# Weight-split pipeline: residual half built by a negated copy and an accumulating DMA, with the staging slots and look-ahead rebalanced

A Trainium2 kernel in Tile, reviewed for correctness before it was run.

## The reference

~~~python
import math
import jax, jax.numpy as jnp
from jax import lax
import numpy as np
D_MODEL = 1024
BATCH = 1
SEQ = 512
DEPTH = 2
DEC_BATCH = 8
DEC_SEQ = 1
PAST_LEN = 256
PAGE_SIZE = 128
D_MIX = D_MODEL
D_BR = D_MIX // 4
HD = 64
H_A = D_BR // HD
H_B = D_BR // HD
H_C = D_BR // HD
CHUNK_A = 64
LB_FLOOR = 1e-30
LORA_W = 32
LORA_A = 32
RWKV_GN_EPS = 64e-5
C_CONFIGS = ((128, 1), (512, 4), (2048, 16))
C_WIN_MAX = 2048
Q_BLOCK = 128
MASK_VALUE = -1e30
ROPE_THETA = 10000.0
POOL_WINDOWS = (2, 4, 8, 16)
POOL_MAX = 16
D_POOL_G = D_BR // len(POOL_WINDOWS)
EPS = 1e-6
A_W = 4 * D_BR
B_SHIFT_W = 3 * D_BR + LORA_W + LORA_A
B_W = B_SHIFT_W + D_BR
C_W = 4 * D_BR
D_W = 2 * D_BR
D_IN = A_W + B_W + C_W + D_W
kernel_name = "hymba_hgrn2_rwkv7_dilated_pool_decoder_step"
F32 = jnp.float32
def rms_norm(x, g, eps=EPS):
    xf = x.astype(F32)
    y = xf * lax.rsqrt(jnp.mean(xf * xf, axis=-1, keepdims=True) + eps)
    return (y * g.astype(F32)).astype(x.dtype)
def rope(x, pos):
    half = x.shape[-1] // 2
    inv_freq = jnp.float32(ROPE_THETA) ** (-jnp.arange(half, dtype=F32) / half)
    ang = pos.astype(F32)[:, None] * inv_freq[None, :]
    cos = jnp.cos(ang)[None, :, None, :]
    sin = jnp.sin(ang)[None, :, None, :]
    xf = x.astype(F32)
    x1, x2 = xf[..., :half], xf[..., half:]
    return jnp.concatenate([x1 * cos - x2 * sin, x2 * cos + x1 * sin], axis=-1).astype(x.dtype)
def hgrn2_scan(q, logf, k, v, s0):
    B, T, H, DK = q.shape
    C = math.gcd(T, CHUNK_A)
    n = T // C
    def to_chunks(a):
        return a.reshape(B, n, C, H, a.shape[-1]).transpose(1, 0, 3, 2, 4)
    xs = tuple(to_chunks(a) for a in (q, logf, k, v))
    causal = jnp.tril(jnp.ones((C, C), dtype=bool))[:, :, None]
    def step(s, inp):
        qb, gb, kb, vb = inp
        G = jnp.cumsum(gb, axis=2)
        o_inter = jnp.einsum('bhtk,bhkv->bhtv', qb * jnp.exp(G), s)
        diff = G[:, :, :, None, :] - G[:, :, None, :, :]
        decay = jnp.where(causal, jnp.exp(jnp.where(causal, diff, 0.0)), 0.0)
        att = jnp.einsum('bhtk,bhsk,bhtsk->bhts', qb, kb, decay)
        o_intra = jnp.einsum('bhts,bhsv->bhtv', att, vb)
        G_last = G[:, :, -1:, :]
        s_new = jnp.exp(G_last[:, :, 0, :])[..., None] * s + jnp.einsum(
            'bhsk,bhsv->bhkv', kb * jnp.exp(G_last - G), vb)
        return s_new, o_inter + o_intra
    s_fin, o = lax.scan(step, s0, xs)
    o = o.transpose(1, 0, 3, 2, 4).reshape(B, T, H, v.shape[-1])
    return o, s_fin
def rwkv7_scan(r, logw, k, v, a_vec, b_vec, s0):
    def step(s, inp):
        rt, wt, kt, vt, at, bt = inp
        sa = jnp.einsum('bhij,bhj->bhi', s, at)
        s = (s * jnp.exp(wt)[:, :, None, :] + sa[..., None] * bt[:, :, None, :]
             + vt[..., None] * kt[:, :, None, :])
        return s, jnp.einsum('bhij,bhj->bhi', s, rt)
    xs = tuple(jnp.moveaxis(a, 1, 0) for a in (r, logw, k, v, a_vec, b_vec))
    s_fin, y = lax.scan(step, s0, xs)
    return jnp.moveaxis(y, 0, 1), s_fin
def dilated_attention(q, k_ext, v_ext):
    B, T, H, Dh = q.shape
    P = k_ext.shape[1] - T
    QB = math.gcd(T, Q_BLOCK)
    nb = T // QB
    scale = Dh ** -0.5
    q_blocks = q.reshape(B, nb, QB, H, Dh).transpose(1, 0, 2, 3, 4)
    def block(args):
        qblk, bi = args
        e = P + bi * QB + jnp.arange(QB)
        outs, lses = [], []
        for (w, d) in C_CONFIGS:
            j = jnp.arange(w // d + 1)
            idx = e[:, None] - j[None, :] * d
            valid = idx >= 0
            idxc = jnp.maximum(idx, 0)
            kg = k_ext[:, idxc]
            vg = v_ext[:, idxc]
            s = jnp.einsum('bqhd,bqnhd->bhqn', qblk, kg, preferred_element_type=F32) * scale
            s = jnp.where(valid[None, None], s, MASK_VALUE)
            m = jnp.max(s, axis=-1, keepdims=True)
            p = jnp.exp(s - m)
            den = jnp.sum(p, axis=-1)
            o = jnp.einsum('bhqn,bqnhd->bhqd', p, vg.astype(F32)) / den[..., None]
            outs.append(o)
            lses.append(m[..., 0] + jnp.log(den))
        wts = jax.nn.softmax(jnp.stack(lses, axis=0), axis=0)
        o = jnp.sum(wts[..., None] * jnp.stack(outs, axis=0), axis=0)
        return o.transpose(0, 2, 1, 3)
    out = lax.map(block, (q_blocks, jnp.arange(nb)))
    return out.transpose(1, 0, 2, 3, 4).reshape(B, T, H, Dh).astype(q.dtype)
def multiscale_pool(u_ext, pos0, T):
    P = u_ext.shape[1] - T
    cs = jnp.cumsum(jnp.pad(u_ext.astype(F32), ((0, 0), (POOL_MAX, 0), (0, 0))), axis=1)
    e = P + jnp.arange(T)
    pos = pos0 + e
    hi = cs[:, POOL_MAX + e]
    outs = []
    for g, w in enumerate(POOL_WINDOWS):
        sl = slice(g * D_POOL_G, (g + 1) * D_POOL_G)
        s = hi[..., sl] - cs[:, POOL_MAX + e - w, sl]
        cnt = jnp.minimum(w, pos + 1).astype(F32)
        outs.append(s / cnt[None, :, None])
    return jnp.concatenate(outs, axis=-1) - u_ext[:, P:].astype(F32)
def mixer_hgrn2(pa, s0, lb, onorm_g):
    B, T, _ = pa.shape
    q, fl, i, g = jnp.split(pa.astype(F32), 4, axis=-1)
    q = jax.nn.silu(q)
    logf = jnp.logaddexp(jax.nn.log_sigmoid(fl),
                         jnp.log(jnp.maximum(lb, LB_FLOOR)) + jax.nn.log_sigmoid(-fl))
    k = jnp.exp(jnp.log1p(-lb) + jax.nn.log_sigmoid(-fl))
    heads = lambda a: a.reshape(B, T, H_A, HD)
    o, s_fin = hgrn2_scan(heads(q), heads(logf), heads(k), heads(i), s0.astype(F32))
    o = rms_norm(o, onorm_g.reshape(H_A, HD)).reshape(B, T, D_BR)
    return o * jax.nn.silu(g), s_fin
def mixer_rwkv7(pb, shift0, s0, mu, w0, w2, a0, a2, k_k, k_a, r_k, gn_w, gn_b):
    B, T, _ = pb.shape
    pbf = pb.astype(F32)
    xs, g = pbf[..., :B_SHIFT_W], pbf[..., B_SHIFT_W:]
    prev = jnp.concatenate([shift0[:, None, :].astype(F32), xs[:, :-1]], axis=1)
    xm = xs + (prev - xs) * mu
    r, k, v, xw, xa = jnp.split(xm, [D_BR, 2 * D_BR, 3 * D_BR, 3 * D_BR + LORA_W], axis=-1)
    w = -jax.nn.softplus(-(w0 + jnp.tanh(xw) @ w2)) - 0.5
    logw = -jnp.exp(w)
    a = jax.nn.sigmoid(a0 + xa @ a2)
    heads = lambda t: t.reshape(B, T, H_B, HD)
    kk = heads(k * k_k)
    kk = kk / jnp.maximum(jnp.sqrt(jnp.sum(kk * kk, axis=-1, keepdims=True)), 1e-12)
    k = k * (1.0 + (a - 1.0) * k_a)
    rh, kh, vh, ah = heads(r), heads(k), heads(v), heads(a)
    y, s_fin = rwkv7_scan(rh, heads(logw), kh, vh, -kk, kk * ah, s0.astype(F32))
    mean = jnp.mean(y, axis=-1, keepdims=True)
    var = jnp.mean(jnp.square(y - mean), axis=-1, keepdims=True)
    y = ((y - mean) * lax.rsqrt(var + RWKV_GN_EPS)).reshape(B, T, D_BR) * gn_w + gn_b
    bonus = jnp.sum(rh * kh * r_k.reshape(H_B, HD), axis=-1, keepdims=True) * vh
    out = (y + bonus.reshape(B, T, D_BR)) * jax.nn.silu(g)
    return out, s_fin, xs[:, -1]
def mixer_dilated(pc, kbuf, vbuf, pos, qn_g, kn_g):
    B, T, _ = pc.shape
    q, k, v, g = jnp.split(pc, 4, axis=-1)
    heads = lambda t: t.reshape(B, T, H_C, HD)
    q = rope(rms_norm(heads(q), qn_g), pos)
    k = rope(rms_norm(heads(k), kn_g), pos)
    v = heads(v)
    k_ext = jnp.concatenate([kbuf.astype(k.dtype), k], axis=1)
    v_ext = jnp.concatenate([vbuf.astype(v.dtype), v], axis=1)
    o = dilated_attention(q, k_ext, v_ext).reshape(B, T, D_BR)
    return o.astype(F32) * jax.nn.silu(g.astype(F32)), k, v
def mixer_pool(pd, pbuf, t0, w_pool, p_scale):
    B, T, _ = pd.shape
    u, g = jnp.split(pd, 2, axis=-1)
    u_ext = jnp.concatenate([pbuf.astype(u.dtype), u], axis=1)
    pooled = multiscale_pool(u_ext, t0 - pbuf.shape[1], T)
    mixed = jnp.einsum('btgc,gcd->btgd', pooled.reshape(B, T, len(POOL_WINDOWS), D_POOL_G),
                       w_pool.astype(F32)).reshape(B, T, D_BR) * p_scale
    return mixed * jax.nn.silu(g.astype(F32)), u
def run_group(x, c, t0, sA, sBw, sBs, ck, cv, cd,
              ada_w, ada_b, norm_g, w_in, w_out, a_lb_logits, a_onorm_g,
              b_mu, b_w0, b_w2, b_a0, b_a2, b_k_k, b_k_a, b_r_k, b_gn_w, b_gn_b,
              c_qnorm_g, c_knorm_g, d_w_pool, d_scale):
    B, T, _ = x.shape
    pos = t0 + jnp.arange(T)
    lb_sm = jax.nn.softmax(a_lb_logits.astype(F32), axis=0)
    lower_bounds = jnp.cumsum(lb_sm, axis=0) - lb_sm[0:1]
    c_keep = min(C_WIN_MAX, T)
    d_keep = min(POOL_MAX - 1, T)
    nA, nBw, nBs, nK, nV, nD = [], [], [], [], [], []
    for l in range(DEPTH):
        mod = jax.nn.silu(c) @ ada_w[l] + ada_b[l]
        shift, scale, gate = jnp.split(mod, 3, axis=-1)
        h = rms_norm(x, norm_g[l]) * (1.0 + scale[:, None, :]) + shift[:, None, :]
        proj = h @ w_in[l]
        pa, pb, pc, pd = jnp.split(proj, [A_W, A_W + B_W, A_W + B_W + C_W], axis=-1)
        oA, sA_new = mixer_hgrn2(pa, sA[l], lower_bounds[l], a_onorm_g[l])
        oB, sBw_new, sBs_new = mixer_rwkv7(pb, sBs[l], sBw[l], b_mu[l], b_w0[l], b_w2[l], b_a0[l],
                                           b_a2[l], b_k_k[l], b_k_a[l], b_r_k[l], b_gn_w[l], b_gn_b[l])
        oC, k_new, v_new = mixer_dilated(pc, ck[l], cv[l], pos, c_qnorm_g[l], c_knorm_g[l])
        oD, u_new = mixer_pool(pd, cd[l], t0, d_w_pool[l], d_scale[l])
        mix = jnp.concatenate([oA, oB, oC, oD], axis=-1).astype(x.dtype)
        x = x + gate[:, None, :] * (mix @ w_out[l])
        nA.append(sA_new.astype(sA.dtype))
        nBw.append(sBw_new.astype(sBw.dtype))
        nBs.append(sBs_new.astype(sBs.dtype))
        nK.append(k_new[:, T - c_keep:].astype(ck.dtype))
        nV.append(v_new[:, T - c_keep:].astype(cv.dtype))
        nD.append(u_new[:, T - d_keep:].astype(cd.dtype))
    return (x, jnp.stack(nA), jnp.stack(nBw), jnp.stack(nBs),
            jnp.stack(nK), jnp.stack(nV), jnp.stack(nD))
def setup_inputs(seed: int = 0) -> dict:
    key = jax.random.key(seed)
    ks = jax.random.split(key, 40)
    nrm = lambda k, s, sc=1.0: sc * jax.random.normal(k, s, dtype=F32)
    c_buf = min(C_WIN_MAX, PAST_LEN)
    return {
        "x_prompt": nrm(ks[0], (BATCH, SEQ, D_MODEL)),
        "x_sample": nrm(ks[1], (DEC_BATCH, DEC_SEQ, D_MODEL)),
        "state_A": nrm(ks[2], (DEPTH, DEC_BATCH, H_A, HD, HD), 0.3),
        "state_B_wkv": nrm(ks[3], (DEPTH, DEC_BATCH, H_B, HD, HD), 0.3),
        "state_B_shift": nrm(ks[4], (DEPTH, DEC_BATCH, B_SHIFT_W)),
        "cache_C_k": nrm(ks[5], (DEPTH, DEC_BATCH, c_buf, H_C, HD)),
        "cache_C_v": nrm(ks[6], (DEPTH, DEC_BATCH, c_buf, H_C, HD)),
        "cache_D_pool": nrm(ks[7], (DEPTH, DEC_BATCH, POOL_MAX - 1, D_BR)),
        "c_prompt": nrm(ks[8], (BATCH, D_MODEL)),
        "c_sample": nrm(ks[9], (DEC_BATCH, D_MODEL)),
        "ada_w": nrm(ks[10], (DEPTH, D_MODEL, 3 * D_MODEL), D_MODEL ** -0.5),
        "ada_b": nrm(ks[11], (DEPTH, 3 * D_MODEL), 0.02),
        "norm_g": 1.0 + nrm(ks[12], (DEPTH, D_MODEL), 0.02),
        "w_in": nrm(ks[13], (DEPTH, D_MODEL, D_IN), D_MODEL ** -0.5),
        "w_out": nrm(ks[14], (DEPTH, D_MIX, D_MODEL), D_MIX ** -0.5),
        "a_lb_logits": nrm(ks[15], (DEPTH, D_BR), 0.5),
        "a_onorm_g": 1.0 + nrm(ks[16], (DEPTH, D_BR), 0.02),
        "b_mu": jax.random.uniform(ks[17], (DEPTH, B_SHIFT_W), dtype=F32),
        "b_w0": jax.random.uniform(ks[18], (DEPTH, D_BR), dtype=F32, minval=-4.0, maxval=1.0),
        "b_w2": nrm(ks[19], (DEPTH, LORA_W, D_BR), 0.1),
        "b_a0": nrm(ks[20], (DEPTH, D_BR), 0.1),
        "b_a2": nrm(ks[21], (DEPTH, LORA_A, D_BR), 0.1),
        "b_k_k": 0.85 + nrm(ks[22], (DEPTH, D_BR), 0.05),
        "b_k_a": 1.0 + nrm(ks[23], (DEPTH, D_BR), 0.05),
        "b_r_k": nrm(ks[24], (DEPTH, D_BR), 0.1),
        "b_gn_w": 1.0 + nrm(ks[25], (DEPTH, D_BR), 0.02),
        "b_gn_b": nrm(ks[26], (DEPTH, D_BR), 0.02),
        "c_qnorm_g": 1.0 + nrm(ks[27], (DEPTH, HD), 0.02),
        "c_knorm_g": 1.0 + nrm(ks[28], (DEPTH, HD), 0.02),
        "d_w_pool": nrm(ks[29], (DEPTH, len(POOL_WINDOWS), D_POOL_G, D_POOL_G), D_POOL_G ** -0.5),
        "d_scale": 1.0 + nrm(ks[30], (DEPTH, D_BR), 0.1),
    }
def reference(x_prompt, x_sample, state_A, state_B_wkv, state_B_shift, cache_C_k, cache_C_v,
              cache_D_pool, c_prompt, c_sample, ada_w, ada_b, norm_g, w_in, w_out,
              a_lb_logits, a_onorm_g, b_mu, b_w0, b_w2, b_a0, b_a2, b_k_k, b_k_a, b_r_k,
              b_gn_w, b_gn_b, c_qnorm_g, c_knorm_g, d_w_pool, d_scale):
    weights = (ada_w, ada_b, norm_g, w_in, w_out, a_lb_logits, a_onorm_g,
               b_mu, b_w0, b_w2, b_a0, b_a2, b_k_k, b_k_a, b_r_k, b_gn_w, b_gn_b,
               c_qnorm_g, c_knorm_g, d_w_pool, d_scale)
    B = x_prompt.shape[0]
    p_sA = jnp.zeros((DEPTH, B, H_A, HD, HD), state_A.dtype)
    p_sBw = jnp.zeros((DEPTH, B, H_B, HD, HD), state_B_wkv.dtype)
    p_sBs = jnp.zeros((DEPTH, B, B_SHIFT_W), state_B_shift.dtype)
    p_ck = jnp.zeros((DEPTH, B, 0, H_C, HD), cache_C_k.dtype)
    p_cv = jnp.zeros((DEPTH, B, 0, H_C, HD), cache_C_v.dtype)
    p_cd = jnp.zeros((DEPTH, B, 0, D_BR), cache_D_pool.dtype)
    y_prompt, pA, pBw, pBs, pK, pV, pD = run_group(
        x_prompt, c_prompt, 0, p_sA, p_sBw, p_sBs, p_ck, p_cv, p_cd, *weights)
    y_sample, sA, sBw, sBs, sK, sV, sD = run_group(
        x_sample, c_sample, PAST_LEN, state_A, state_B_wkv, state_B_shift,
        cache_C_k, cache_C_v, cache_D_pool, *weights)
    return (y_prompt, y_sample, pA, sA, pBw, sBw, pBs, sBs, pK, sK, pV, sV, pD, sD)
_first_inputs = setup_inputs
def setup_inputs(seed=0):
    import zlib
    import numpy as np
    out = dict(_first_inputs(seed))
    spreads = {}
    factors = {}
    for name, (base, spread) in spreads.items():
        noise = np.random.default_rng([zlib.crc32(name.encode()), seed]).standard_normal(out[name].shape)
        drawn = base * np.exp(spread * noise) if base else spread * noise
        out[name] = __import__('jax').numpy.asarray(drawn.astype(out[name].dtype))
    for name, factor in factors.items():
        out[name] = (out[name] * factor).astype(out[name].dtype)
    return out
_narrow_inputs = setup_inputs
def setup_inputs(seed=0):
    out = dict(_narrow_inputs(seed))
    wider = {'a_onorm_g': 10.52, 'b_gn_w': 10.1, 'b_gn_b': 10.03, 'c_qnorm_g': 12.0, 'c_knorm_g': 3.18}
    for name, times in wider.items():
        mean = out[name].mean()
        out[name] = (mean + times * (out[name] - mean)).astype(out[name].dtype)
    return out
_drawn_inputs = setup_inputs
def setup_inputs(seed=0):
    import zlib
    import numpy as np
    out = dict(_drawn_inputs(seed))
    spreads = {}
    factors = {'c_qnorm_g': 5.113}
    for name, (base, spread) in spreads.items():
        noise = np.random.default_rng([zlib.crc32(name.encode()), seed]).standard_normal(out[name].shape)
        drawn = base * np.exp(spread * noise) if base else spread * noise
        out[name] = __import__('jax').numpy.asarray(drawn.astype(out[name].dtype))
    for name, factor in factors.items():
        out[name] = (out[name] * factor).astype(out[name].dtype)
    return out
~~~

## The kernel before

This version passed the check below.

Parts that the change does not touch are left out, as marked.

~~~python
import itertools
import math
from contextlib import ExitStack
import numpy as np
import concourse.bass as bass
import concourse.tile as tile
from concourse import mybir
from concourse._compat import with_exitstack
F32 = mybir.dt.float32
F32R = mybir.dt.float32r
I32 = mybir.dt.int32
U8 = mybir.dt.uint8
AF = mybir.ActivationFunctionType
ALU = mybir.AluOpType
AX = mybir.AxisListType
PSUM = bass.MemoryType.PSUM
DEPTH = 2
DM = 1024
TP = 512
NB = 8
NT = TP + NB
HALF = ((0, 256), (256, 520))
EPS = 1e-6
GN_EPS = 64e-5
LB_FLOOR = 1e-30
DECAY = math.exp(-0.5)
NEG = -1e30
NOLD = 32
NREC = 128
NKEY = NREC + NOLD
FW = NT + 8
FBUFS = {"f": 23, "mix": 3, "h": 10, "big": 4, "wraw": 6, "wpart": 3}
RATIO = 1.11
LAT = 1.3
SPLIT = 7
FIRST = (2, 3)
MIX = "ABCD"
PCOL = {}
_n = 0
for _name, _w in (("ada_b", 24), ("norm_g", 8), ("lb0", 2), ("lb1", 2), ("onorm", 2), ("mu", 7),
                  ("w0", 2), ("a0", 2), ("k_k", 2), ("k_a", 2), ("r_k", 2), ("gn_w", 2), ("gn_b", 2),
                  ("qn", 1), ("kn", 1), ("ds", 2)):
    PCOL[_name] = (_n, _n + _w)
    _n += _w
NPAR = _n
TILES = [("wa", 1792, 64)]
for _nm, _c in (("bv", 1536), ("br", 1024), ("bk", 1280), ("af", 256), ("aq", 0), ("ai", 512), ("ck", 2368),
                ("dg", 3392), ("ag", 768), ("cq", 2112), ("cv", 2624), ("bg", 1856), ("cg", 2880), ("du", 3136)):
    TILES += [(_nm + "0", _c, 128), (_nm + "1", _c + 128, 128)]
def host_constants():
    c = {}
    f = np.float32
    idx = np.arange(128)
    c["ident"] = np.eye(128, dtype=f)
    c["blk"] = (idx[:, None] // 64 == idx[None, :] // 64).astype(f)
    c["ones"] = np.ones((128, 128), f)
    s = idx % 64
    t = np.arange(64)
    mright = np.zeros((128, 6, 32), np.int32)
    for i in range(6):
        b = 1 << i
        m = (s[:, None] // (2 * b) == t[None, :] // (2 * b)) & (s[:, None] // b % 2 == 0) & (t[None, :] // b % 2 == 1)
        mright[:, i] = m[:, t // b % 2 == 1]
    c["mright"] = mright
    u, w = idx[:, None] % 32, np.arange(32)[None, :]
    m16 = np.zeros((128, 2, 32), np.int32)
    m16[:, 0] = (u < 16) & (w >= 16)
    m16[:, 1] = (u >= 16) & (w < 16)
    c["m16"] = m16
    c["half"] = (idx[:, None] // 16 % 2 == np.arange(2)[None, :]).astype(f)
    eye = (s[:, None] == t[None, :]).astype(f)
    c["eye64"] = eye
    mb = np.zeros((128, 2, 64), f)
    mb[:, 0] = s[:, None] < t[None, :]
    mb[:, 1] = s[:, None] <= t[None, :]
    c["mb"] = mb
    seg = np.ones((128, TP), f)
    seg[:, ::64] = 0.0
    c["seg"] = seg
    scale = 64 ** -0.5
    d = 128 * 3 + (np.arange(128)[:, None]) - np.arange(512)[None, :]
    mult = (((d >= 0) & (d <= 128)).astype(np.int64) + ((d >= 0) & (d % 4 == 0) & (d <= 512))
            + ((d >= 0) & (d % 16 == 0)))
    c["atab"] = np.where(mult > 0, np.log(np.maximum(mult, 1)) / scale, NEG).astype(f)
    ds = np.concatenate([256 - np.arange(128, 256), 256 - 4 * np.arange(32), [0]])
    mult = ((ds <= 128).astype(np.int64) + (ds % 4 == 0) + (ds % 16 == 0))
    c["stab"] = np.tile((np.log(mult) / scale).astype(f)[None, :], (128, 1))
    half = 32
    inv = np.power(f(10000.0), (-np.arange(half, dtype=f) / f(half)).astype(f)).astype(f)
    pos = np.concatenate([np.arange(TP), np.full(NB, 256)]).astype(f)
    ang = (pos[:, None] * inv[None, :]).astype(f)
    cos, sin = np.cos(ang).astype(f).T, np.sin(ang).astype(f).T
    c["rope"] = np.stack([np.tile(np.concatenate([cos, cos], 0), (2, 1)),
                          np.tile(np.concatenate([-sin, sin], 0), (2, 1))], 1)
    win = np.repeat(np.array([[2, 8], [4, 16]]), 64, axis=0)
    c["pinv"] = (1.0 / win).astype(f)
    pc = np.zeros((128, 2, 16), f)
    for j in range(2):
        pc[:, j] = win[:, j:j + 1] / np.minimum(win[:, j:j + 1], np.arange(16)[None, :] + 1)
    c["pcor"] = pc
    hm, hs = np.zeros((128, 128), f), np.zeros((128, 16), f)
    for b in range(8):
        for h in range(4):
            i = 32 * (b // 2) + 4 * (b % 2) + h
            hm[i, 64 * (h % 2):64 * (h % 2) + 64] = 1.0
            hs[i, (h // 2) * 8 + b] = 1.0
    c["hm"], c["hs"] = hm, hs
    return c
CONST_SHAPES = {k: (v.shape, v.dtype) for k, v in host_constants().items()}
class Flow:
    def __init__(self, ratio):
        self.t = 0.0
        self.done = set()
        self.streams = []
        self.pj, self.pj_wait = None, None
        self.debt = 0.0
        self.ratio = ratio
    def add(self, gen, prio=0):
        self.streams.append([prio, 0.0, None, gen, True])
        self.streams.sort(key=lambda e: e[0])
    def _step_pj(self):
        try:
            c = next(self.pj)
        except StopIteration:
            self.pj = None
            return
        if isinstance(c, str):
            self.pj_wait = c
            return
        self.t += c
        self.debt -= c
    def _ready(self, e):
        return (e[2] is None or e[2] in self.done) and e[1] <= self.t
    def _step(self, e):
        try:
            r = next(e[3])
        except StopIteration:
            self.streams.remove(e)
            return
        if isinstance(r, str):
            e[2] = r
            return
        e[2] = None
        cost, lat = r[0:2]
        e[4] = len(r) == 2
        self.t += cost
        e[1] = self.t + lat * LAT
        self.debt = max(self.debt, -2000.0) + cost * self.ratio
    def run(self):
        while self.pj is not None or self.streams:
            pj = self.pj is not None and (self.pj_wait is None or self.pj_wait in self.done)
            if pj and self.debt > 0:
                self._step_pj()
                continue
            ready = [e for e in self.streams if self._ready(e)]
            e = next((e for e in ready if not e[4]), ready[0] if ready else None)
            if e is not None:
                self._step(e)
            elif pj:
                self._step_pj()
            else:
                free = [e for e in self.streams if e[2] is None or e[2] in self.done]
                assert free, [e[2] for e in self.streams]
                self.t = min(e[1] for e in free)
@with_exitstack
def trunk(ctx: ExitStack, tc: tile.TileContext, I, O):
    nc = tc.nc
    V, A, G, PE = nc.vector, nc.scalar, nc.gpsimd, nc.tensor
    cst = ctx.enter_context(tc.tile_pool(name="cst", bufs=1))
    sb = ctx.enter_context(tc.tile_pool(name="sb", bufs=1))
    ps = ctx.enter_context(tc.tile_pool(name="ps", bufs=1, space=PSUM))
    dram = ctx.enter_context(tc.tile_pool(name="dram", bufs=1, space=bass.MemoryType.DRAM))
    def stile(shape, tag, bufs, dt=F32, name=None):
        return sb.tile(shape, dt, tag=tag, name=name or tag, bufs=bufs)
    def fmw(name):
        return sb.tile([128, 2, FW], F32, tag="f", name=name, bufs=FBUFS["f"])
    def fm(name):
        return fmw(name)[:, :, 0:NT]
    def f1k(name):
        return fmw(name).rearrange("p a b -> p (a b)")[:, 0:1024]
    def f1kr(name):
        return stile([128, 2, FW], "f", FBUFS["f"], F32R, name).rearrange("p a b -> p (a b)")[:, 0:1024]
    def big_t(name):
        return sb.tile([128, 1024], F32, tag="big", name=name, bufs=FBUFS["big"])
    def fmix(name):
        return sb.tile([128, 2, NT], F32, tag="mix", name=name, bufs=FBUFS["mix"])
    def half_t(name):
        return sb.tile([128, NT], F32, tag="h", name=name, bufs=FBUFS["h"])
    def h512(name):
        return half_t(name)[:, 0:512]
    def mm_ps(name):
        return ps.tile([128, 512], F32, tag="mm", name=name, bufs=4)
    def sm_ps(name):
        return ps.tile([128, 512], F32, tag="sm", name=name, bufs=1)
    def pj_ps(name):
        return ps.tile([128, 264], F32, tag="pj", name=name, bufs=3)
    def tt(out, a, b, op, eng=V):
        return eng.tensor_tensor(out=out, in0=a, in1=b, op=op)
    def mul(out, a, b, eng=V):
        return tt(out, a, b, ALU.mult, eng)
    def add(out, a, b, eng=V):
        return tt(out, a, b, ALU.add, eng)
    def sub(out, a, b, eng=V):
        return tt(out, a, b, ALU.subtract, eng)
    def ts(out, a, s1, op0, s2=None, op1=None, eng=V):
        if op1 is None:
            return eng.tensor_scalar(out=out, in0=a, scalar1=s1, scalar2=None, op0=op0)
        return eng.tensor_scalar(out=out, in0=a, scalar1=s1, scalar2=s2, op0=op0, op1=op1)
    def stt(out, a, s, b, op0, op1):
        return V.scalar_tensor_tensor(out=out, in0=a, scalar=s, in1=b, op0=op0, op1=op1)
    def act(out, a, func, bias=0.0, scale=1.0, acc=None):
        kw = {} if acc is None else {"accum_out": acc}
        return A.activation(out, a, func, bias=bias, scale=scale, **kw)
    def copy(out, a):
        return A.activation(out, a, AF.Copy)
    def logistic(t):
        act(t, t, AF.Ln, bias=1.0)
        act(t, t, AF.Exp, scale=-1.0)
    def mm(out, lhsT, rhs, start=True, stop=True):
        return PE.matmul(out, lhsT, rhs, start=start, stop=stop)
    def bc(ap, shape):
        return ap.to_broadcast(shape)
    load = nc.sync.dma_start
    def load_x(src):
        xs = [fm(f"x{i}") for i in range(4)]
        for i in range(4):
            load(xs[i], src[:, 2 * i:2 * i + 2, :])
        return xs
    C = {}
    def load_const(name):
        shape, dt = CONST_SHAPES[name]
        if dt == np.int32:
            w = h512("wide")[:, 0:int(np.prod(shape[1:]))].bitcast(I32)
            load(w, I["c_" + name].rearrange("p a b -> p (a b)"))
            t = cst.tile(list(shape), U8, tag="c_" + name, name="c_" + name)
            V.tensor_copy(t.rearrange("p a b -> p (a b)"), w)
        else:
            t = cst.tile(list(shape), F32, tag="c_" + name, name="c_" + name)
            load(t, I["c_" + name])
        C[name] = t
    sc = cst.tile([128, 8, 32], F32, name="sc")
    load(sc, I["cT"])
    x = load_x(I["x"])
    par = cst.tile([128, DEPTH, NPAR], F32, name="par")
    nc.scalar.dma_start(par, I["par"])
    for name in ("ident", "ones"):
        load_const(name)
    ident, ones = C["ident"], C["ones"]
    PR, SM = slice(0, 512), slice(512, 520)
    ROWS = (slice(0, 64), slice(64, 128))
    Q4 = [slice(32 * i, 32 * i + 32) for i in range(4)]
    def P(l, name, j=0, n=1):
        a, _ = PCOL[name]
        return par[:, l, a + j:a + j + n]
    eps_t = cst.tile([128, 4], F32, name="eps_t")
    V.memset(eps_t[:, 0:1], EPS)
    V.memset(eps_t[:, 1:2], GN_EPS)
    V.memset(eps_t[:, 2:3], 10.0 * math.log(2.0))
    EPS_AP, GN_AP, KK_AP = eps_t[:, 0:1], eps_t[:, 1:2], eps_t[:, 2:3]
    sg_c = h512("sg_c")[:, 0:256].rearrange("p (k b) -> p k b", k=8)
    act(sg_c, sc, AF.Exp, scale=-1.0)
    logistic(sg_c)
    mul(sc, sc, sg_c)
    lbm = cst.tile([128, DEPTH, 2], F32, name="lbm")
    omlb = cst.tile([128, DEPTH, 2], F32, name="omlb")
    omka = cst.tile([128, DEPTH, 2], F32, name="omka")
    nwa0 = cst.tile([128, DEPTH, 4], F32, name="nwa0")
    def small_params():
        lt = cst.tile([128, 8, 2], F32, name="lt")
        l0, l1 = P(0, "lb0", 0, 2), P(0, "lb1", 0, 2)
        tt(lt[:, 0], l0, l1, ALU.max)
        sub(lt[:, 1], l0, lt[:, 0])
        sub(lt[:, 2], l1, lt[:, 0])
        act(lt[:, 1:3], lt[:, 1:3], AF.Exp)
        add(lt[:, 3], lt[:, 1], lt[:, 2])
        V.reciprocal(lt[:, 4], lt[:, 3])
        mul(lt[:, 5], lt[:, 1], lt[:, 4])
        mul(lt[:, 6], lt[:, 2], lt[:, 4])
        sub(lbm[:, 0], lt[:, 5], lt[:, 5])
        add(lt[:, 7], lt[:, 5], lt[:, 6])
        sub(lbm[:, 1], lt[:, 7], lt[:, 5])
        ts(omlb, lbm, -1.0, ALU.mult, 1.0, ALU.add)
        ts(lbm, lbm, LB_FLOOR, ALU.max)
        for l in range(DEPTH):
            ts(omka[:, l], P(l, "k_a", 0, 2), -1.0, ALU.mult, 1.0, ALU.add)
            ts(nwa0[:, l, 0:2], P(l, "w0", 0, 2), -1.0, ALU.mult)
            ts(nwa0[:, l, 2:4], P(l, "a0", 0, 2), -1.0, ALU.mult)
    modA, modS, modG = {}, {}, {}
    def ada_part(l, f0, nf, spare=0, ahead=1, pin=False):
        gates = nf == 8
        def pinned(ins):
            return tc.keep_in_program_order(ins) if pin else ins
        c0, width = (2048, 1024) if gates else (256 * f0, 256 * nf)
        nk = 2 if nf == 1 else 1
        W, kp = width * nk // 4, 1024 // width
        pt = (pj_ps if kp > 1 else sm_ps if l and gates else mm_ps)("ada")[:, 0:W]
        ws = []
        for i in range(8 // kp + ahead):
            if i < 8 // kp:
                w = (f1k if i < spare else big_t)("adaw")
                w = w.rearrange("p (k n) -> p k n", k=kp)
                load(w, I["ada_w"][l, :, i * kp:(i + 1) * kp, c0:c0 + width])
                ws.append(w)
            if i < ahead:
                if i == ahead - 1:
                    yield 0.0, 0.0
                continue
            for k in range((i - ahead) * kp, (i - ahead + 1) * kp):
                for g in range(4 // nk):
                    r4 = Q4[nk * g + k % nk]
                    mm(pt[r4, :], sc[:, k, :], ws[i - ahead][:, k % kp, W * g:W * g + W],
                       start=(k < nk), stop=(k >= 8 - nk))
            if ahead > 1:
                yield 450.0, 1500.0
            elif (i - ahead) % 2:
                yield 900.0, 3000.0
        raw = half_t("adar")[:, 0:W]
        pinned(copy(raw, pt))
        yield 0.0, 600.0
        nq = W // 128
        pT = sm_ps("adaT")[:, 0:128 * nq // nk]
        if nk == 1:
            for q in range(nq):
                PE.transpose(pT[:, q * 128:q * 128 + 128], raw[:, q * 128:(q + 1) * 128], ident)
        else:
            mm(pT, raw, pairs)
        n = 1 if gates else 2
        m = cst.tile([128, n, nf, 9], F32, name=f"mod{l}{f0}{nf}")
        src = pT.rearrange("p (q g f b) -> p f g q b" if nf == 4 else "p (q f g b) -> p f g q b", q=nq, b=32, f=n)
        for f in range(n):
            bias = P(l, "ada_b", 16 if gates else 8 * f + f0, nf).rearrange("p (g q) -> p g q", q=nq)
            add(m[:, f].rearrange("p (g q) b -> p g q b", q=nq), src[:, f, :, :, 0:9],
                bc(bias[:, :, :, None], [128, nf // nq, nq, 9]))
        if gates:
            modG[l] = m[:, 0]
        else:
            g = P(l, "norm_g", f0, nf)
            stt(m[:, 1], m[:, 1], 1.0, bc(g[:, :, None], [128, nf, 9]), ALU.add, ALU.mult)
            for k in range(nf):
                modS[l, f0 + k], modA[l, f0 + k] = m[:, 0, k, :], m[:, 1, k, :]
        yield 240.0, 600.0
    wq, wraw, wparts = [], {}, {}
    wstate = {"raw": 0, "split": 0, "at": {}}
    def w_extend(groups, halves=(0, 1)):
        for group in groups:
            for g in halves:
                for key, src, M in group:
                    wstate["at"][key, g] = len(wq)
                    wq.append((key, g, src, M))
    def w_fetch(upto):
        while wstate["raw"] < min(upto, len(wq)):
            key, g, src, M = wq[wstate["raw"]]
            w = stile([128, 4, 128], "wraw", FBUFS["wraw"])
            load(w[:, :, 0:M], src.rearrange("p (k m) -> p k m", k=8)[:, 4 * g:4 * g + 4, :])
            wraw[key, g] = w
            wstate["raw"] += 1
    def w_split(upto):
        w_fetch(upto)
        while wstate["split"] < min(upto, len(wq)):
            key, g, src, M = wq[wstate["split"]]
            w = wraw.pop((key, g))
            hi = stile([128, 4, 128], "whi", FBUFS["wpart"], F32R)
            lo = stile([128, 4, 128], "wlo", FBUFS["wpart"], F32R) if M == 128 else hi[:, :, M:2 * M]
            if 2 <= wstate["split"] < 4:
                G.tensor_copy(hi[:, :, 0:M], w[:, :, 0:M])
            else:
                copy(hi[:, :, 0:M], w[:, :, 0:M])
            sub(lo[:, :, 0:M], w[:, :, 0:M], hi[:, :, 0:M].bitcast(F32), eng=G)
            wparts[key, g] = hi, lo
            wstate["split"] += 1
    def w_get(key, g):
        i = wstate["at"][key, g]
        w_split(i + 3)
        w_fetch(i + 5)
        return wparts[key, g]
    def project(group, xt, each_k=None, k0=0, k1=8):
        p = [[(pj_ps if i == 0 else mm_ps)(f"pj{hf}") for hf in range(2)] for i in range(len(group))]
        parts = {}
        def step(i, hf, k):
            key, M, _ = group[i]
            if (i, k // 4) not in parts:
                parts[i, k // 4] = w_get(key, k // 4)
            hi, lo = parts[i, k // 4]
            a, b = HALF[hf]
            xhi, xlo = xt(k)
            ops = [(hi, xhi), (hi, xlo)] + ([(lo, xhi)] if M == 128 else [])
            for n, (wt, x) in enumerate(ops):
                mm(p[i][hf][:, 0:b - a], wt[:, k % 4, :], x[:, a:b],
                   start=k == k0 and n == 0, stop=k == k1 - 1 and n == len(ops) - 1)
        n = len(group)
        if n > 1:
            for k in range(k0, k1):
                if each_k:
                    each_k(k)
                for i in range(n):
                    for hf in range(2):
                        step(i, hf, k)
                yield sum(660.0 if M == 128 else 440.0 for _, M, _ in group)
        else:
            step(0, 0, k0)
            yield 330.0
            for k in range(k0, k1):
                if k < k1 - 1:
                    step(0, 0, k + 1)
                step(0, 1, k)
                yield 660.0
        for i, (key, M, use) in enumerate(group):
            if M == 128:
                use([(p[i][hf][:, 0:b - a], slice(a, b)) for hf, (a, b) in enumerate(HALF)])
            else:
                raw = half_t("bwr")[0:M]
                for hf, (a, b) in enumerate(HALF):
                    copy(raw[:, a:b], p[i][hf][M:2 * M, 0:b - a])
                    add(raw[:, a:b], p[i][hf][0:M, 0:b - a], raw[:, a:b])
                use(None, raw)
    def split(hi, lo, src, eng=V):
        copy(hi, src)
        sub(lo, src, hi.bitcast(F32), eng=eng)
    def evac(dst, halves):
        (p0, c0), (p1, c1) = halves
        copy(dst[:, c0], p0)
        V.tensor_copy(dst[:, c1], p1)
    def blk_sum(src, use, on=False):
        al = slice(None)
        if "blkr" not in C:
            C["blkr"] = cst.tile([128, 128], F32R, name="blkr")
            V.tensor_copy(C["blkr"], C["blk"])
        hi = stile([128, 2, FW], "f", FBUFS["f"], F32R, name="bshi")
        lo = stile([128, 2, FW], "f", FBUFS["f"], F32R, name="bslo")[:, :, 0:NT]
        for th in range(2):
            split(hi[:, th, 0:NT], lo[:, th, :], src[:, th, :])
        yield 0.0, 1800.0, "on"
        for th in range(2):
            p = mm_ps("bs")
            mm(p, C["blkr"], hi[:, th, PR], True, False)
            mm(p, C["blkr"], lo[:, th, PR], False, True)
            use(p, (al, th, PR))
            if th:
                p = sm_ps("bss")
                o = p[:, 0:16].rearrange("p (a b) -> p a b", a=2)
                mm(o, C["blk"], src[:, :, SM])
                use(o, (al, al, SM))
            yield (450.0, 0.0, "on") if not th else (450.0, 700.0, "on") if on else (450.0, 700.0)
    def to_tm(dst, src, other):
        s4 = src[:, :, PR].rearrange("p a (c t) -> p a c t", t=64)
        for pp in range(2):
            d4 = dst[pp].rearrange("p (c a) d -> p a c d", a=2)
            for tg in range(2):
                for dg in range(2):
                    tc.keep_in_program_order(
                        V.transpose(d4[Q4[2 * (pp ^ other) + tg], :, :, 32 * dg:32 * dg + 32],
                                    s4[Q4[2 * pp + dg], :, :, 32 * tg:32 * tg + 32]))
                yield 0.0, 1200.0
    def to_tokens(dst, src):
        for i in range(2):
            p = mm_ps("tok")
            for c in range(2):
                for th in range(2):
                    a = 128 * (2 * i + c)
                    PE.transpose(p[:, 256 * c + 128 * th:256 * c + 128 * th + 128], src[:, th, a:a + 128], ident)
            copy(dst[:, 2 * i:2 * i + 2, :], p.rearrange("p (c n) -> p c n", c=2))
            yield 430.0, 700.0 * i
    def sflat(ap):
        return ap.rearrange("p (b t v) -> p b t v", b=4, t=2)
    def scols(ap, i):
        ap = ap.rearrange("p t b -> p b t")
        return bc(ap[:, 4 * i:4 * i + 4, :, None], [128, 4, 2, 64])
    def sample_values(v, dr):
        c = stile([128, NB, 2], "svc", 2)
        V.tensor_copy(c, v[:, :, SM].rearrange("p t b -> p b t"))
        p = sm_ps("svT")[0:16, 0:128]
        PE.transpose(p, c.rearrange("p b t -> p (b t)"), ident)
        t = stile([16, 128], "svt", 2)
        copy(t, p)
        load(dr, t)
        out = []
        for i in range(2):
            o = h512("sv").rearrange("p (n v) -> p n v", v=64)
            for pp, r in enumerate(ROWS):
                load(o[r], bc(dr[8 * i:8 * i + 8, 64 * pp:64 * pp + 64].unsqueeze(0), [64, 8, 64]))
            out.append(o.rearrange("p (b t) v -> p b t v", t=2))
        return out
    def sample_queries(q):
        z = stile([128, NB, 2, 2], "sz", 2)
        V.memset(z, 0.0)
        for pp, r in enumerate(ROWS):
            V.tensor_copy(z[r, :, :, pp], q[r].rearrange("p t b -> p b t"))
        return z
    def sample_read(S, z):
        p = sm_ps("srd")[:, 0:32]
        p4 = p.rearrange("p (b t a) -> p t b a", t=2, a=2)
        for b in range(NB):
            mm(p[:, 4 * b:4 * b + 4], S[b // 4][:, b % 4, :, :].rearrange("p t v -> p (t v)"),
               z[:, b, :, :].rearrange("p t a -> p (t a)"))
        o = stile([128, 2, NB], "so", 2)
        for pp, r in enumerate(ROWS):
            for th, r2 in enumerate(ROWS):
                V.tensor_copy(o[r, th, :], p4[r2, th, :, pp])
        return o
    class Layer:
        def __init__(self):
            self.t, self.res = {}, {}
        def tile(self, name):
            if name not in self.t:
                self.t[name] = fm(name)
            return self.t[name]
    def use_raw(L, name, j):
        def use(halves):
            evac(L.tile(name)[:, j], halves)
        return use
    def use_silu(l, L, name, j):
        def use(halves):
            raw = half_t("raw")
            g = half_t("gate") if (l, name) in gates else L.tile(name)[:, j]
            for p, c in halves:
                act(g[:, c], p, AF.Exp, scale=-1.0)
                V.tensor_copy(raw[:, c], p)
            logistic(g)
            mul(g, g, raw, eng=G)
            if (l, name) in gates:
                load(gates[l, name][:, j, :], g)
        return use
    def again(src):
        t = [half_t("again") for _ in range(2)]
        for j in range(2):
            load(t[j], src[:, j, :])
        return t
    def gate(l, name):
        return again(gates[l, name])
    def use_af(l, L, j):
        def use(halves):
            f, k = L.tile("af")[:, j], L.tile("ak")[:, j]
            s = half_t("s1")
            for p, c in halves:
                act(k[:, c], p, AF.Exp)
                act(s[:, c], p, AF.Exp, scale=-1.0)
            logistic(k)
            logistic(s)
            stt(f, k, lbm[:, l, j:j + 1], s, ALU.mult, ALU.add)
            ts(k, k, omlb[:, l, j:j + 1], ALU.mult)
        return use
    def stream_A(l, L, flow):
        yield "aq1"
        yield 0.0, 3500.0
        q = L.t["aq"]
        att = f1k("aatt").rearrange("p (a t) -> p a t", t=64)
        qz = [f1k("aqz").rearrange("p (c a t) -> p c a t", a=2, t=64) for _ in range(2)]
        for th in range(2):
            G.memset(qz[th], 0.0)
            for pp, r in enumerate(ROWS):
                copy(qz[th][r, :, pp, :], q[r, th, PR].rearrange("p (c t) -> p c t", t=64))
        zq = sample_queries(q[:, :, SM])
        yield 0.0, 2500.0
        yield "af1"
        f, k = L.t["af"], L.t["ak"]
        for hf in range(2):
            p = mm_ps("adg")
            for c in range(4 * hf, 4 * hf + 4):
                for th in range(2):
                    i = 128 * (2 * (c // 2 % 2) + th)
                    mm(p[ROWS[c % 2], i:i + 128].rearrange("p (a t) -> p a t", a=2),
                       k[:, th, 64 * c:64 * c + 64], qz[th][:, c])
            mul(att[:, 8 * hf:8 * hf + 8, :], p.rearrange("p (a t) -> p a t", t=64),
# ... lines 564 to 566 left out
        v = L.tile("av")
# ... lines 568 to 621 left out
        S = f1k("aS").rearrange("p (t c v) -> p t c v", t=2, c=8)
# ... lines 623 to 673 left out
    def shift_mix(l, L, xs, dd, rows, col):
        sub(dd[:, 1:512], xs[:, 0:511], xs[:, 1:512], eng=G)
        ts(dd[:, 0:1], xs[:, 0:1], -1.0, ALU.mult)
        sub(dd[:, SM], L.sh[rows, col, :], xs[:, SM])
        V.tensor_copy(L.outp[rows, col, :], xs[:, 511:520])
        stt(dd, dd, P(l, "mu", col)[rows], xs, ALU.mult, ALU.add)
# ... lines 680 to 699 left out
    def stream_B(l, L, flow):
# ... lines 701 to 703 left out
        load(wa, I["wa2"][:, l])
        wr = stile([128, NT], "h", FBUFS["h"], F32R, name="wr")[0:96, 0:512].rearrange("p (s n) -> p s n", s=2)
        copy(wr, wa)
        sub(wr[64:96], wa[64:96], wr[64:96].bitcast(F32))
        xr = stile([128, 2, FW], "f", FBUFS["f"], F32R, name="xr")[0:96, :, 0:NT]
        for s in range(2):
            x, hi, lo = L.wm[Q4[s]], xr[Q4[s], s], xr[Q4[1 - s], s]
            copy(hi, x)
            copy(xr[Q4[2], s], x)
            sub(lo, x, hi.bitcast(F32))
        yield 0.0, 5500.0
        for s, dst in enumerate((sg, a)):
# ... lines 716 to 733 left out
        V.tensor_copy(lm, Lc[:, :, :, 31])
        sub(fac, Lc[:, :, :, 63], lm)
        add(fac[:, :, 0:7], fac[:, :, 0:7], lm[:, :, 1:8])
        act(fac, fac, AF.Exp, scale=-DECAY)
        for j in range(2):
            sub(Lc[:, j], Lc[:, j], bc(lm[:, j, :, None], [128, 8, 64]))
        wdec = stile([128, 2, NB], "bwd", 2)
        act(wdec, sg[:, :, SM], AF.Exp, scale=-DECAY)
        yield 0.0, 2000.0
        sub(sg[:, :, PR], Lp, sg[:, :, PR])
        act(sg[:, :, PR], sg[:, :, PR], AF.Exp, scale=-DECAY)
        act(E[:, :, PR], Lp, AF.Exp, scale=-DECAY)
# ... lines 746 to 802 left out
        Z, X = [], []
# ... lines 804 to 819 left out
        MB = [f1k(f"bMB{i}").rearrange("p (i t) -> p i t", t=64) for i in range(2)]
# ... lines 821 to 849 left out
        W, WT = (h512(n).rearrange("p (n t) -> p n t", t=32) for n in ("bX", "bXT"))
# ... lines 851 to 870 left out
        KB = [f1k(f"bKB{pp}").rearrange("p (i d) -> p i d", d=64) for pp in range(2)]
# ... lines 872 to 888 left out
        Y = h512("bZ")
        copy(Y, p)
        Y = three(Y)
# ... lines 892 to 902 left out
        XF = f1k("bXF").rearrange("p (n t) -> p n t", t=64)
# ... lines 904 to 941 left out
        UV = None
        for c in range(8):
# ... lines 944 to 948 left out
            R = stile([128, 2, 64], "bR", 2)
# ... lines 950 to 954 left out
            UV = stile([128, 2, 2, 64], "bUV", 3)
# ... lines 956 to 1016 left out
    def stream_C(l, L, flow):
# ... lines 1018 to 1039 left out
        def stack(th):
            qs[th], ks[th] = (f1kr(n).rearrange("p (a b) -> p a b", a=2) for n in ("cqs", "cks"))
            kl[th] = stile([128, NT], "h", FBUFS["h"], F32R, "ckl")[:, 0:512]
            for pp in range(2):
                r, o = ROWS[pp], ROWS[1 - pp]
# ... lines 1045 to 1047 left out
                copy(ks[th][o, pp], x)
                sub(qs[th][o, pp], y, qs[th][r, pp].bitcast(F32), eng=V)
                sub(kl[th][r], x, ks[th][r, pp].bitcast(F32), eng=V)
        def scores(n):
            th, i = items[n]
# ... lines 1053 to 1105 left out
    def stream_CS(l, L, flow):
# ... lines 1107 to 1137 left out
        S = h512("csS")[:, 0:NKEY + 1]
# ... lines 1139 to 1150 left out
        PT = h512("csPT")[:, 0:160]
# ... lines 1152 to 1193 left out
    def stream_D(l, L):
# ... lines 1195 to 1199 left out
        S, t2, t4 = fm("dS"), fmw("dt2"), fmw("dt4")
        lo, hi, al = slice(0, 64), slice(64, 128), slice(0, 128)
        e = G
        add(t2[al, 0, 1:528], u[al, 0, 1:528], u[al, 0, 0:527], eng=e)
        yield 0.0, 1300.0
        add(t2[al, 1, 1:528], u[al, 1, 1:528], u[al, 1, 0:527], eng=e)
        yield 0.0, 1300.0
        V.tensor_copy(S[lo, 0, PR], t2[lo, 0, 16:528])
        add(S[hi, 0, PR], t2[hi, 0, 16:528], t2[hi, 0, 14:526], eng=e)
        yield 0.0, 1300.0
        add(t4[al, 1, 3:528], t2[al, 1, 3:528], t2[al, 1, 1:526], eng=e)
        yield 0.0, 1300.0
        add(S[lo, 1, PR], t4[lo, 1, 16:528], t4[lo, 1, 12:524], eng=e)
        add(t4[hi, 0, 7:528], t4[hi, 1, 7:528], t4[hi, 1, 3:524], eng=e)
        yield 0.0, 2600.0
        add(S[hi, 1, PR], t4[hi, 0, 16:528], t4[hi, 0, 8:520], eng=e)
        yield 0.0, 1300.0
        mul(S[:, :, 0:16], S[:, :, 0:16], C["pcor"])
        cd = half_t("dcd")[:, 0:240].rearrange("p (a b c) -> p a b c", a=2, b=NB)
        load(cd, I["cD"][l])
        for rows, j, w in ((lo, 0, 2), (hi, 0, 4), (lo, 1, 8), (hi, 1, 16)):
            V.tensor_reduce(out=S[rows, j, SM], in_=cd[rows, j, :, 16 - w:15], axis=AX.X, op=ALU.add)
        add(S[:, :, SM], S[:, :, SM], us[:, :, 15:23])
# ... lines 1223 to 1255 left out
    def normalise(l, xs, rstd):
# ... lines 1257 to 1265 left out
        def first(k):
            sa, ss = modA[l, k], modS[l, k]
            xk, hi = xs[k // 2][:, k % 2, :], hh[k // 4][:, k % 4, :]
            t = temps[k] = half_t("nt")
            for c in parts(k):
                if done(k):
                    ts(t[:, c], xk[:, c], sa[:, 0:1], ALU.mult)
                else:
                    pinned(stt(t[:, c], xk[:, c], sa[:, 0:1], rstd[:, c], ALU.mult, ALU.mult))
                act(hi[:, c], t[:, c], AF.Identity, bias=ss[:, 0:1])
            e = V if done(k) else G
            mul(t[:, SM], xk[:, SM], sa[:, 1:9], eng=e)
            if not done(k):
                mul(t[:, SM], t[:, SM], rstd[:, SM], eng=e)
            add(t[:, SM], t[:, SM], ss[:, 1:9], eng=e)
            copy(hi[:, SM], t[:, SM])
        def second(k):
            t, ss = temps.pop(k), modS[l, k]
            hi, lo = hh[k // 4][:, k % 4, :], hl[k // 4][:, k % 4, :]
            for c in parts(k):
                pinned(stt(lo[:, c], t[:, c], ss[:, 0:1], hi[:, c].bitcast(F32), ALU.add, ALU.subtract))
            sub(lo[:, SM], t[:, SM], hi[:, SM].bitcast(F32), eng=V if done(k) else G)
        def make(k):
            if not l or k == 0:
# ... lines 1290 to 1301 left out
    def layer(l, xs, rstd, x_src, soon, scaled=None):
        L = Layer()
        flow = Flow(RATIO)
        dsts = {"bk": lambda: L.tile("bk"), "br": lambda: L.tile("br"), "bv": lambda: L.tile("bv")}
# ... lines 1306 to 1460 left out
    xmid = dram.tile([128, 8, NT], F32, name="xmid")
    gates = {(l, n): dram.tile([128, 2, NT], F32, name=f"{n}{l}") for l in range(DEPTH) for n in ("ag", "bg", "cg", "dg")}
    bons = [dram.tile([128, 2, NT], F32, name=f"bon{l}") for l in range(DEPTH)]
    svs = {(l, n): dram.tile([16, 128], F32, name=f"sv{l}{n}") for l in range(DEPTH) for n in "AB"}
# ... lines 1465 to 1486 left out
    for part in soon:
        next(part)
    w_fetch(FBUFS["wraw"])
    x, acc, tail, soon = layer(0, x, rstd, I["x"], soon, scaled)
    layer(1, x, norm_scale(acc, tail), xmid, soon)
# ... lines 1492 to 1495 left out
W_COLS = _off
_OUT_SHAPES = {
# ... lines 1498 to 1563 left out
def unpack(o):
# ... lines 1565 to 1575 left out
    D = o["D"].transpose(0, 3, 2, 1).reshape(DEPTH, 23, 256)
# ... lines 1577 to 1580 left out
def kernel(**inputs):
# ... lines 1582 to 1586 left out
    for name, v in d.items():
        arrays[f"in_{name}_dram"] = v
        I[name] = nc.dram_tensor(f"in_{name}_dram", v.shape, mybir.dt.from_np(v.dtype), kind="ExternalInput").ap()
    for name, shape in _OUT_SHAPES.items():
        O[name] = nc.dram_tensor(f"out_{name}_dram", shape, F32, kind="ExternalOutput").ap()
# ... lines 1592 to 1598 left out
~~~

## The change

Each 128-column weight block is split into a rounded float32r part `hi` and a residual `lo = w - hi`, so that float32r matmuls recover near-fp32 accuracy. The change takes the elementwise subtraction off GpSimd. ScalarE writes `-hi` into `lo`, and a GpSimd-issued DMA then adds `w` onto it. The split runs one block further ahead to cover the DMA latency, paid for by trading two raw slots for one more slot in each of the `whi` and `wlo` rings.

~~~diff
--- before.py
+++ after.py
@@ -28,9 +28,9 @@
 NOLD = 32
 NREC = 128
 NKEY = NREC + NOLD
 FW = NT + 8
-FBUFS = {"f": 23, "mix": 3, "h": 10, "big": 4, "wraw": 6, "wpart": 3}
+FBUFS = {"f": 23, "mix": 3, "h": 10, "big": 4, "wraw": 4, "wpart": 4}
 RATIO = 1.11
 LAT = 1.3
 SPLIT = 7
 FIRST = (2, 3)
@@ -364,14 +364,18 @@
             if 2 <= wstate["split"] < 4:
                 G.tensor_copy(hi[:, :, 0:M], w[:, :, 0:M])
             else:
                 copy(hi[:, :, 0:M], w[:, :, 0:M])
-            sub(lo[:, :, 0:M], w[:, :, 0:M], hi[:, :, 0:M].bitcast(F32), eng=G)
+            if M == 128:
+                A.activation(lo, hi.bitcast(F32), AF.Copy, scale=-1.0)
+                G.dma_start(out=lo, in_=w, accum_op=ALU.add)
+            else:
+                sub(lo[:, :, 0:M], w[:, :, 0:M], hi[:, :, 0:M].bitcast(F32), eng=G)
             wparts[key, g] = hi, lo
             wstate["split"] += 1
     def w_get(key, g):
         i = wstate["at"][key, g]
-        w_split(i + 3)
+        w_split(i + 4)
         w_fetch(i + 5)
         return wparts[key, g]
     def project(group, xt, each_k=None, k0=0, k1=8):
         p = [[(pj_ps if i == 0 else mm_ps)(f"pj{hf}") for hf in range(2)] for i in range(len(group))]
~~~

## The check

The check is the build for the chip, then a run in the instruction-level simulator with its race detector on. The run must end, and the outputs must be finite and agree with the reference within bounds. The ways it can end:

A. it passes
B. a data race: two accesses to the same memory (SBUF, PSUM or DRAM) that nothing orders, a PSUM bank conflict among them
C. a semaphore race: a wait that different increments can meet, or an increment or clear that is not ordered with a wait and can change what the wait sees
D. deadlock or hang: instructions wait on each other for ever, whether the build finds the cycle, the simulator stops, or the run times out
E. NaN or inf turns up in an output or on the way
F. wrong values: finite, but they differ from the reference by more than the check allows
G. a read of memory that was never written or still holds another tile's data, or an access out of bounds
H. the build refuses the kernel: no space, an operand or instruction that the hardware rules do not allow, or a check of the builder such as low-precision accumulation
I. the chip stops the program with an error

## The review, before the run

**Ordering on `lo`.** There are three accesses. `A.activation(lo, hi.bitcast(F32), AF.Copy, scale=-1.0)` writes it. `G.dma_start(out=lo, in_=w, accum_op=ALU.add)` reads and rewrites it. The matmuls in `step` then read it.
- All three name the same tile, so the tracked write-after-write and read-after-write edges put a semaphore between each pair.
- The Trainium skill ("DMA: Bandwidth & Descriptors") warns that nothing holds the bytes of an accumulating DMA between its read and its write. No other access to `lo` falls in that window, because the matmuls wait for full completion.
- Source and destination are contiguous `[128, 4, 128]` tiles, so each element is named once.

**Ordering on `w`.** The sync load writes it; the `hi` copy and the DMA read it. The DMA is a tracked reader, so the slot is released only after it completes. Block n+4 cannot overwrite block n in flight.

**Slots.**
- The old `w_get(j)` split through index j+2 with 3 part slots, so the last one needed part j-1 released. The new one splits through j+3 with 4 slots and again needs j-1. The same release is wanted at the same point in the code.
- In a two-tile group, part j-1 may still have matmuls for k = 1..3 to come. They do not depend on part j+3. This held before too.
- Raw: `w_split(i + 4)` then `w_fetch(i + 5)` leaves one unsplit raw block, well under 4 slots. The start-up fetch uses `FBUFS["wraw"]` and becomes 4.
- Raw c needs split c-4, which needs part c-8 gone. Part c already needs part c-4 gone, so four raw slots add no cycle.
- The `wa` blocks take no `wlo` slot, which only loosens that ring.
- ACT now waits for a `wlo` slot where GpSimd used to. The last `lo` matmul directly follows the `hi` ones in `ops`, so no new dependency enters a pinned ACT instruction.

**Space.** A block is 4·128·4 = 2 KiB per partition. Two raw slots return 4 KiB; one more `whi` and one more `wlo` take 4 KiB. The net is zero, and PSUM is untouched.

**Uninitialised reads.** For M == 128 the activation fills the whole `lo` tile before the DMA reads it. `hi` is wholly written, since `0:M` is the full width. The 64-column `wa` path keeps its old subtraction into `hi[:, :, M:2 * M]`.

**Numerics.** `-hi` is already a float32r value, so the negated copy is exact. ScalarE computes func(scale·in + bias), so a Copy with scale -1 should negate. `w - hi` is exact in fp32 and rounded once to float32r on the write, the same result as the old subtraction.

**Least trusted place.** This is the dtype pair on the DMA: `w` is F32 and `lo` is F32R.
- The same skill page says a float32r destination always counts as a cast. It allows both casts and accumulation only on the GpSimd path, which is the one used here. It does not say that one DMA may do both.
- A builder rule that requires equal dtypes when accumulating would refuse the kernel.
- If the cast came before the add, `w` would round to `hi` and `lo` would become exactly 0. That drops the residual and leaves finite, less accurate projections, which the sharpened attention gains would magnify.
- The natural reading is add in fp32, then convert on write. A float32r operand is read as float32, so both addends enter as fp32. The destination keeps its float32r dtype, so the matmul operand is still produced as float32r.

**Other rules checked.** SBUF to SBUF is a legal accumulate target. Each partition moves 512 elements, below the 2048-element limit the page gives for the accumulate unit. There are 128 contiguous rows, so descriptor counts are small. The DMA touches no PSUM.

Chances: A 0.55, B 0.04, C 0.01, D 0.04, E 0.01, F 0.10, G 0.02, H 0.22, I 0.01.

Forecast: A

## The result

The version deadlocked.

~~~text
DeadlockException: Deadlock detected!
Tile sz_6433 (needed by I-6434, InstMemset from kernel.py::489) is waiting for a slot of tag 'sz' (without tag= or offset=, a tile's tag is its name) of pool 'sb' (bufs=2); all of that tag's slots are held by sz_1663, sz_1717.
Tile bT_6866 (needed by I-6870, InstMemset from kernel.py::855) is waiting for a slot of tag 'bT' (without tag= or offset=, a tile's tag is its name) of pool 'sb' (bufs=1); all of that tag's slots are held by bT_1978.
Tile adaw_841 (needed by I-842, InstDMACopy from kernel.py::302) is waiting for a slot of tag 'big' of pool 'sb' (bufs=4); all of that tag's slots are held by adaw_812, adaw_814, adaw_820, adaw_839.
Tile bsh_5617 (needed by I-5618, InstDMACopy from kernel.py::687) is waiting for a slot of tag 'bsh' (without tag= or offset=, a tile's tag is its name) of pool 'sb' (bufs=1); all of that tag's slots are held by bsh_763.
Tile ada_183 (needed by I-300, InstMatmult from kernel.py::220) is waiting for a slot of tag 'pj' of pool 'ps' (bufs=3); all of that tag's slots are held by ada_178, pj0_200, pj1_201.
Tile whi_240 (needed by I-242, InstActivation from kernel.py::215) is waiting for a slot of tag 'whi' (without tag= or offset=, a tile's tag is its name) of pool 'sb' (bufs=4); all of that tag's slots are held by whi_216, whi_219, whi_224, whi_229.
Tile wraw_506 (needed by I-507, InstDMACopy from kernel.py::354) is waiting for a slot of tag 'wraw' (without tag= or offset=, a tile's tag is its name) of pool 'sb' (bufs=4); all of that tag's slots are held by wraw_234, wraw_245, wraw_421, wraw_464.
If the tiles on a line above must be live at the same time, raise bufs= for their tag or give some of them another tag.
  line 1598, in kernel: with tile.TileContext(nc, schedule_with_timeline_sim=True) as tc:
~~~

## The repair

A later version passed the same check. Against the failing version:

~~~diff
--- before.py
+++ after.py
@@ -368,19 +368,19 @@
             if M == 128:
                 A.activation(lo, hi.bitcast(F32), AF.Copy, scale=-1.0)
                 G.dma_start(out=lo, in_=w, accum_op=ALU.add)
             else:
                 sub(lo[:, :, 0:M], w[:, :, 0:M], hi[:, :, 0:M].bitcast(F32), eng=G)
             wparts[key, g] = hi, lo
             wstate["split"] += 1
     def w_get(key, g):
         i = wstate["at"][key, g]
-        w_split(i + 4)
+        w_split(i + 3)
         w_fetch(i + 5)
         return wparts[key, g]
     def project(group, xt, each_k=None, k0=0, k1=8):
         p = [[(pj_ps if i == 0 else mm_ps)(f"pj{hf}") for hf in range(2)] for i in range(len(group))]
         parts = {}
         def step(i, hf, k):
             key, M, _ = group[i]
             if (i, k // 4) not in parts:
                 parts[i, k // 4] = w_get(key, k // 4)
~~~

## Why

**Where the build stops.** The message lists seven waiting tiles. By number, the earliest blocked instruction is I-242, waiting for `whi_240`. Next is I-300, the first matmul into `ada_183`. The other waiters have higher numbers.

**Counting to I-242.** Tiles and instructions share one counter (`wraw_506` / I-507, `adaw_841` / I-842).
- The holders `whi_216`, `whi_219`, `whi_224`, `whi_229` are blocks 0 to 3, split by the first call, `w_get` with i = 0, through `w_split(i + 4)`.
- The gap 216 to 219 is three: a tile, a copy, a `sub`. That is a 64-column block. The later gaps of five are a hi tile, a lo tile, a copy, the negation and the DMA.
- 229 to 233 is block 3. `wraw_234` and its load I-235 are block 4's fetch.
- 236 to 239 are four matmuls: two `ops` for two halves of the first tile, at the first k.
- The second tile then calls `w_get` with i = 1, which splits block 4: `whi_240`, a lo tile at 241, and I-242. Line 215 is the `copy` helper, so I-242 is ScalarE's hi copy.

**Who waits for whom.** I-242 needs block 0's slot. Block 0 still serves k = 1 to 3, and those matmuls come later in the code. They need the normalised input for those k, which needs `modA` and `modS` from `ada_part`. I-300, also later, needs a `pj` slot. `pj0_200` and `pj1_201` stay held until the projection ends, so it must come from `ada_178`, freed by `pinned(copy(raw, pt))` on ScalarE. If that copy is kept behind I-242, the circle is closed.

**Why the earlier version passed.** There, too, the call with i = 1 wanted block 0's slot, but for block 3. The branch `if 2 <= wstate["split"] < 4:` put block 3's hi copy on GpSimd, and its `sub` ran there too. No ScalarE instruction waited there. Lengthening the look-ahead made the first waiter block 4, outside that range and so on ScalarE.

**The repair.** Only `w_split(i + 3)` changed. With four slots, the call with i = 1 puts block 3 in the free fourth slot. Block 4 moves to the call with i = 2, which also fetches block 6. Block 6 cannot have been split, since block 4's split is stuck, so its raw tile must be among the holders: it is `wraw_421`. So that call comes after I-300, far past the six matmuls 247 to 252 that finish the second tile's first k. This is a two-tile group, whose third call comes only when `k // 4` changes or the next projection starts. Block 0 then has no use left. In such a group block i+2 takes the slot of block i-2, already finished. That is a cure there, not a silenced check.

**Not the cause.** The accumulating DMA, the negated copy and the new `FBUFS` all remain in the version that passed. `wraw_234`, `wraw_245`, `wraw_421` and `wraw_464` fill all four raw slots, so the raw tiles of blocks 0 to 3 had been released and the accumulating DMAs of blocks 1 to 3 scheduled (block 0, a 64-column block, has none). The wait of `wraw_506` follows from block 4 being unable to leave its slot.

**Not settled.** The call that passes `pin`, the position of `ada_178`'s copy and the exact reach of `keep_in_program_order` are not printed, so the last link is inferred. Keeping i + 4 with five part slots, or widening the GpSimd range, was not run.

## On a chip

The build refuses the kernel, so no program reaches a chip. If ScalarE were given this order, the wait would be a real hang: the Trainium skill ("PSUM — Partial Sum Buffer") says ScalarE's queue is strict FIFO, so a copy that waits for a slot holds back the later copy on which that slot's release depends. That the order is exactly this one is inferred from the code.

## The review in hindsight

The review gave deadlock 0.04. Its slot arithmetic was right: both versions ask for part j-1 at the same call. "The same release is wanted at the same point in the code" was right too. The step that failed was to stop there, without asking which instruction waits for that release and on which engine. It argued with a relative index j, while `if 2 <= wstate["split"] < 4:` tests the absolute block number. Putting j = 1 in gives block 3 before, on GpSimd, and block 4 after, on ScalarE.

"They do not depend on part j+3" looked only at direct data dependencies, not at what an engine's order can add. The review did reach pinned ScalarE work, but only for the `wlo` slot: "so no new dependency enters a pinned ACT instruction." The `whi` copy was the one to place. `pinned(copy(raw, pt))`, the need of later k for `modA`, and the uses of block 0 at k = 1 to 3 were all printed.

The dtype pair on the DMA, named as the place of least trust, was harmless: the version that passed keeps it.

## What to carry to other kernels

When a look-ahead and its ring grow together, the release wanted at a given call can stay the same while the block that must wait for it becomes a different one. Put in the absolute numbers for the first few trips and see which engine each waiting write lands on, above all where a branch picks the engine by index. For each waiting write, ask whether the holder still has uses later in the code, and whether those uses need any work kept in order behind the waiter. Leaving one slot more than the look-ahead needs can let the holder finish first, as the repair did.
